# A change to a kernel

A Trainium2 kernel in Tile. Each change is traced through the code before it is run; then its result is given, and at the end why.

## The inputs

From the reference program:

~~~python
D_MODEL = 1024
BATCH = 1
SEQ = 1024
DEPTH = 1
CHUNK = 64
M_HEADS = 4
M_HEAD_DIM = D_MODEL // M_HEADS
M_WIDTH = M_HEADS * M_HEAD_DIM
CONV_K = 4
SGU_BLOCK = 128
SGU_GROUPS = 4
SGU_WIDTH = D_MODEL
SGU_GROUP_DIM = SGU_WIDTH // SGU_GROUPS
D_FF = 2816
PROJ_SIZES = (M_WIDTH, M_WIDTH, M_WIDTH, M_WIDTH, M_HEADS, M_HEADS, 2 * SGU_WIDTH, D_MODEL, D_MODEL)
N_PROJ = 4 * M_WIDTH + 2 * M_HEADS + 2 * SGU_WIDTH + 2 * D_MODEL
RMS_EPS = 1e-6
LN_EPS = 1e-5
kernel_name = "hybrid_mlstm_sgu_macaron_block"
_drawn_inputs = setup_inputs
def setup_inputs(seed: int = 0) -> dict:
    key = jax.random.key(seed)
    ks = jax.random.split(key, 20)
    L = DEPTH
    def nrm(k, shape, scale):
        return jax.random.normal(k, shape, jnp.float32) * scale
    return {
        'x': nrm(ks[0], (BATCH, SEQ, D_MODEL), 1.0),
        'ffn1_norm_g': 1.0 + nrm(ks[1], (L, D_MODEL), 0.05),
        'ffn1_w_in': nrm(ks[2], (L, D_MODEL, 2 * D_FF), D_MODEL ** -0.5),
        'ffn1_w_out': nrm(ks[3], (L, D_FF, D_MODEL), D_FF ** -0.5),
        'mix_norm_g': 1.0 + nrm(ks[4], (L, D_MODEL), 0.05),
        'w_mix_in': nrm(ks[5], (L, D_MODEL, N_PROJ), D_MODEL ** -0.5),
        'mlstm_conv_w': nrm(ks[6], (L, CONV_K, 2 * M_WIDTH), CONV_K ** -0.5),
        'mlstm_conv_b': nrm(ks[7], (L, 2 * M_WIDTH), 0.01),
        'mlstm_b_igate': nrm(ks[8], (L, M_HEADS), 0.1),
        'mlstm_b_fgate': jnp.linspace(3.0, 6.0, M_HEADS, dtype=jnp.float32) + nrm(ks[9], (L, M_HEADS), 0.1),
        'mlstm_head_norm_g': 1.0 + nrm(ks[10], (L, M_WIDTH), 0.05),
        'sgu_norm_g': 1.0 + nrm(ks[11], (L, SGU_WIDTH), 0.05),
        'sgu_norm_b': nrm(ks[12], (L, SGU_WIDTH), 0.01),
        'sgu_w_s': nrm(ks[13], (L, SGU_GROUPS, SGU_BLOCK, SGU_BLOCK), SGU_BLOCK ** -0.5),
        'sgu_b_s': 1.0 + nrm(ks[14], (L, SGU_GROUPS, SGU_BLOCK), 0.1),
        'w_mix_out': nrm(ks[15], (L, D_MODEL, D_MODEL), D_MODEL ** -0.5),
        'ffn2_norm_g': 1.0 + nrm(ks[16], (L, D_MODEL), 0.05),
        'ffn2_w_in': nrm(ks[17], (L, D_MODEL, 2 * D_FF), D_MODEL ** -0.5),
        'ffn2_w_out': nrm(ks[18], (L, D_FF, D_MODEL), D_FF ** -0.5),
        'final_norm_g': 1.0 + nrm(ks[19], (D_MODEL,), 0.05),
    }
def setup_inputs(seed=0):
    import zlib
    import numpy as np
    out = dict(_drawn_inputs(seed))
    spreads = {}
    factors = {'mlstm_conv_b': 8.0,
     'mlstm_b_igate': 64.0,
     'mlstm_head_norm_g': 4.565,
     'sgu_norm_g': 4.238,
     'sgu_norm_b': 31.478,
     'ffn2_norm_g': 3.236,
     'sgu_b_s': 2.774}
    for name, (base, spread) in spreads.items():
        noise = np.random.default_rng([zlib.crc32(name.encode()), seed]).standard_normal(out[name].shape)
        drawn = base * np.exp(spread * noise) if base else spread * noise
        out[name] = __import__('jax').numpy.asarray(drawn.astype(out[name].dtype))
    for name, factor in factors.items():
        out[name] = (out[name] * factor).astype(out[name].dtype)
    return out
~~~

## The kernel

This version passes the check below. Parts that the changes do not touch are left out, as marked.

~~~python
from contextlib import ExitStack
import concourse.bass as bass
import concourse.tile as tile
from concourse import mybir
from concourse.masks import make_identity
from concourse._compat import with_exitstack
F32 = mybir.dt.float32
F32R = mybir.dt.float32r
AF = mybir.ActivationFunctionType
ALU = mybir.AluOpType
P = 128
S = 1024
D = 1024
# ... lines 14 to 20 stand in the diff
NC = NH // CK
RMS_EPS = 1e-6
LN_EPS = 1e-5
@with_exitstack
def block_body(ctx, tc, x, ffn1_norm_g, ffn1_w_in, ffn1_w_out, mix_norm_g, w_mix_in, mlstm_conv_w,
               mlstm_conv_b, mlstm_b_igate, mlstm_b_fgate, mlstm_head_norm_g, sgu_norm_g, sgu_norm_b,
               sgu_w_s, sgu_b_s, w_mix_out, ffn2_norm_g, ffn2_w_in, ffn2_w_out, final_norm_g, out):
    nc = tc.nc
    V, A, PE, G = nc.vector, nc.scalar, nc.tensor, nc.gpsimd
    x = x[0]
# ... lines 31 to 39 stand in the diff
        for tag, b in bufs.items():
            psum[tag] = stack.enter_context(
                tc.tile_pool(name=f"{tag}{n}", bufs=b, space=bass.MemoryType.PSUM, reuse_waits="tile"))
# ... lines 43 to 51 stand in the diff
        ts = []
        for t in range(4):
            xt = bigp.tile([P, D], F32, tag="big", name="xtok")
            nc.sync.dma_start(out=xt, in_=x[h * NH + t * P:h * NH + (t + 1) * P, :])
            ts.append(xt)
        return ts
    tok = [load_tokens(0), None]
    warm = cst.tile([P, 1], F32, name="warm")
    G.memset(warm, 1.0)
    A.activation(out=warm, in_=warm, func=AF.Sqrt)
    ident = cst.tile([P, P], F32, name="ident")
    make_identity(nc, ident)
    ones = cst.tile([P, P], F32, name="ones")
    G.memset(ones, 1.0)
    rows = t512()[:, 0:P]
    at = 0
    col = {}
    for nm, src in (("g1", ffn1_norm_g), ("gm", mix_norm_g), ("g2", ffn2_norm_g), ("hg", mlstm_head_norm_g),
                    ("sg", sgu_norm_g), ("sb", sgu_norm_b), ("cb", mlstm_conv_b)):
        n = src.shape[-1] // P
        nc.sync.dma_start(out=rows[at:at + n, :], in_=src[0].rearrange("(a p) -> a p", p=P))
        col[nm] = at
        at += n
    for j in range(4):
        nc.sync.dma_start(out=rows[at:at + 16, :], in_=mlstm_conv_w[0, j].rearrange("(a p) -> a p", p=P))
        col["cw%d" % j] = at
        at += 16
    pt = psm()
    PE.transpose(out=pt[:, 0:P], in_=rows, identity=ident)
    par = cst.tile([P, P], F32, name="par")
# ... lines 82 to 88 stand in the diff
        raw = rawp.tile([P, n, nc_], F32, tag="raw", name="raw")
        rs = slice(ks[0] * P, (ks[0] + n) * P)
        nc.sync.dma_start(out=raw[:, 0:n, 0:2 * P],
                          in_=w_rows[rs, c0:c0 + 2 * P].rearrange("(k p) c -> p k c", p=P))
# ... lines 93 to 103 stand in the diff
        if todo:
            todo.pop(0)()
    def feature_pair(w_rows, c0, act, tag, kgroups=((0, 1, 2, 3), (4, 5, 6, 7)), ready=None, ts=slice(0, NH)):
        banks = [None, None]
        last = kgroups[-1][-1]
        first = kgroups[0][0]
        for ks in kgroups:
            w = ready.pop(0) if ready else load_unit(w_rows, ks, c0)
            for j in range(2):
                if banks[j] is None:
                    banks[j] = bank(tag)[:, ts]
                for i, k in enumerate(ks):
                    for pi, (a, b) in enumerate(PROD):
                        PE.matmul(out=banks[j], lhsT=w[:, a, i, j * P:(j + 1) * P], rhs=act[k][:, b, ts],
                                  start=(k == first and pi == 0), stop=(k == last and pi == 2))
        return banks
    def token_pair(w_rows, c0, act):
        banks = [None, None]
        for u, ks in enumerate(((0, 1, 2, 3), (4, 5, 6, 7))):
            w = load_unit(w_rows, ks, c0)
            for t in range(4):
                if banks[t // 2] is None:
                    banks[t // 2] = bank("mm")
                o = banks[t // 2][:, (t % 2) * 2 * P:(t % 2 + 1) * 2 * P]
                for i, k in enumerate(ks):
                    for pi, (a, b) in enumerate(PROD):
                        PE.matmul(out=o, lhsT=act[k][:, b, t * P:(t + 1) * P], rhs=w[:, a, i, :],
                                  start=(t % 2 == 0 and k == 0 and pi == 0),
                                  stop=(t % 2 == 1 and k == 7 and pi == 2), skip_group_check=True)
        return banks
    def token_pair_wide(w_rows, c0, extra, act):
        ws = [load_unit(w_rows, ks, c0, extra) for ks in ((0, 1, 2), (3, 4, 5), (6, 7))]
# ... lines 136 to 145 left out
    def split(src, dst):
        A.copy(out=dst[:, 0, :], in_=src)
        V.tensor_tensor(out=dst[:, 1, :], in0=src, in1=dst[:, 0, :].bitcast(F32), op=ALU.subtract)
    def newton(v, r, pool, n):
        t = pool.tile([P, n], F32, tag=f"nw{n}", name="nw")
        V.tensor_tensor(out=t, in0=r, in1=r, op=ALU.mult)
        V.tensor_tensor(out=t, in0=t, in1=v, op=ALU.mult)
        V.tensor_scalar(out=t, in0=t, scalar1=-0.5, scalar2=1.5, op0=ALU.mult, op1=ALU.add)
        V.tensor_tensor(out=r, in0=r, in1=t, op=ALU.mult)
    def split2(src, dst):
        A.copy(out=dst[:, 0], in_=src)
        V.tensor_tensor(out=dst[:, 1], in0=src, in1=dst[:, 0].bitcast(F32), op=ALU.subtract)
    class Stats:
        def __init__(self, n=4):
            self.acc, self.n = None, n
        def add(self, src):
            if self.acc is None:
                self.acc = sp.tile([P, NH], F32, tag="acc", name="acc", bufs=1)[:, 0:self.n * P]
                A.activation(out=self.acc, in_=src, func=AF.Square)
            else:
                sq = t512()[:, 0:self.n * P]
                A.activation(out=sq, in_=src, func=AF.Square)
                V.tensor_tensor(out=self.acc, in0=self.acc, in1=sq, op=ALU.add)
        def rstd(self):
            ps, n = psm(), self.n
            for t in range(n):
                PE.matmul(out=ps[:, t:t + 1], lhsT=self.acc[:, t * P:(t + 1) * P], rhs=ones[:, 0:1],
                          start=(t == 0), stop=(t == n - 1), skip_group_check=True)
            v = sp.tile([P, n], F32, tag=f"var{n}", name="var")
            V.tensor_scalar(out=v, in0=ps[:, 0:n], scalar1=1.0 / D, scalar2=RMS_EPS, op0=ALU.mult, op1=ALU.add)
            r = sp.tile([P, n], F32, tag=f"rstd{n}", name="rstd")
            A.activation(out=r, in_=v, func=AF.Sqrt)
            V.reciprocal(out=r, in_=r)
            newton(v, r, sp, n)
            return r
        def bcast(self):
            r = self.rstd()
            dg = t512()
            for t in range(4):
                V.tensor_scalar(out=dg[:, t * P:(t + 1) * P], in0=ident, scalar1=r[:, t:t + 1], scalar2=None,
# ... lines 186 to 192 stand in the diff
        res = [bigp.tile([P, 2, NH], F32R, tag="big", name="xn") for _ in range(KT)]
        def one(d):
            src = srcs[d]() if callable(srcs[d]) else srcs[d]
            t = t512()
            V.scalar_tensor_tensor(out=t, in0=src, scalar=pc(gname, d), in1=bc, op0=ALU.mult, op1=ALU.mult)
            split(t, res[d])
        for d in range(KT):
            if later:
                todo.append(lambda d=d: one(d))
# ... lines 202 to 272 stand in the diff
        Mp = pool("Mp", 8)
        qp = pool("qp", 1)
        xrp = pool("xrp", 2)
        prp = pool("prp", 2)
# ... lines 277 to 282 stand in the diff
        G.memset(v.bitcast(F32), 0.0)
        G.memset(v.bitcast(F32)[:, 0, :, HD:HD + 1], 1.0)
        halo = c1.tile([P, 16, 3], F32, name="halo")
        G.memset(halo, 0.0)
        Cst = [c1.tile([P, 2, HD + 2], F32, name=f"C{h}") for h in range(HEADS)]
        def gates(gT):
            f = gT[:, :, 4:8]
            sm = lambda n: ss.tile([P, NC, 4], F32, tag=n, name=n)
            u, z, z2, hh, mn = sm("u"), sm("z"), sm("z2"), sm("hh"), sm("mn")
            V.scalar_tensor_tensor(out=u, in0=f, scalar=-1.0, in1=f, op0=ALU.mult, op1=ALU.max)
            A.activation(out=u, in_=u, func=AF.Exp, scale=-1.0)
            V.tensor_scalar(out=z, in0=u, scalar1=2.0, scalar2=None, op0=ALU.add)
            V.reciprocal(out=z, in_=z)
            V.tensor_tensor(out=z, in0=z, in1=u, op=ALU.mult)
            V.tensor_tensor(out=z2, in0=z, in1=z, op=ALU.mult)
            V.tensor_scalar(out=hh, in0=z2, scalar1=1.0 / 13.0, scalar2=None, op0=ALU.mult)
            for n in (11.0, 9.0, 7.0, 5.0, 3.0):
                V.scalar_tensor_tensor(out=hh, in0=hh, scalar=1.0 / n, in1=z2, op0=ALU.add, op1=ALU.mult)
            V.scalar_tensor_tensor(out=hh, in0=hh, scalar=1.0, in1=z, op0=ALU.add, op1=ALU.mult)
            V.tensor_scalar(out=mn, in0=f, scalar1=0.0, scalar2=None, op0=ALU.min)
            V.scalar_tensor_tensor(out=mn, in0=hh, scalar=-2.0, in1=mn, op0=ALU.mult, op1=ALU.add)
            pl = psm()
            for c in range(NC):
                PE.transpose(out=pl[0:4, c * P:(c + 1) * P], in_=mn[:, c, :], identity=ident)
            lf = t512()
            A.copy(out=lf[0:4, :], in_=pl[0:4, :])
            pi_ = psm()
            for c in range(NC):
                PE.transpose(out=pi_[0:4, c * P:(c + 1) * P], in_=gT[:, c, 0:4], identity=ident)
            bl = t512()
# ... lines 313 to 350 left out
        def rsqrt(v, n, eps, scale=1.0):
            a = ss.tile([P, n], F32, tag=f"rs{n}", name="rs")
# ... lines 353 to 358 left out
        def sgu_v(xn):
            gz = [bigp.tile([P, D], F32, tag="big", name="gz") for _ in range(4)]
            stt = ss.tile([P, 4, 4, 6], F32, tag="stt", name="stt", bufs=1)
            gT = ss.tile([P, NC, 8], F32, tag="gT", name="gT")
            for c in range(4):
# ... lines 364 to 367 left out
                for t in range(4):
                    if c == 0:
                        V.tensor_tensor(out=gT[:, t, :], in0=b[t][:, 2 * P:2 * P + 8], in1=bif, op=ALU.add)
                        src = b[t][:, 0:2 * P]
                    else:
                        src = b[t // 2][:, (t % 2) * 2 * P:(t % 2 + 1) * 2 * P]
                    dst = gz[t][:, c * 2 * P:(c + 1) * 2 * P]
# ... lines 375 to 386 left out
        def sgu_mix(gz):
            Ms = []
            for ct in range(KT):
                ps = psm()
# ... lines 391 to 426 left out
        def mlstm(h, half, q, k, v, gt):
            rd, tk = gt
            bc = mbp.tile([P, 2, NH], F32, tag="mbc", name="mbc")
# ... lines 430 to 509 left out
            rs = rsqrt(vr, NC, LN_EPS)
# ... lines 511 to 515 left out
        def fillers(h, xn, Ms):
            Gt = []
            b = feature_pair(wmi, CO + h * HD, xn, "mm")
            for j in range(2):
                g = gp.tile([P, NH], F32, tag="G", name="G")
                A.activation(out=g, in_=b[j], func=AF.Sigmoid)
                Gt.append(g)
            for cb, fn in ((CGM, AF.Sigmoid), (CU, AF.Gelu), (CGS, AF.Sigmoid)):
                b = feature_pair(wmi, cb + h * HD, xn, "mm")
                for j in range(2):
                    t = t512()
                    A.activation(out=t, in_=b[j], func=fn)
                    dst = Gt[j] if cb == CGM else Ms[2 * h + j]
                    V.tensor_tensor(out=dst, in0=dst, in1=t, op=ALU.mult)
            return Gt
        def merge(h, num, Gt, Ms):
            for j in range(2):
                ph = psm()
                for c in range(NC):
                    PE.transpose(out=ph[:, c * P:(c + 1) * P], in_=num[:, c, j * P:(j + 1) * P], identity=ident)
                t = t512()
                V.scalar_tensor_tensor(out=t, in0=ph, scalar=pc("hg", 2 * h + j), in1=Gt[j], op0=ALU.mult, op1=ALU.mult)
                V.tensor_tensor(out=Ms[2 * h + j], in0=Ms[2 * h + j], in1=t, op=ALU.add)
        def mix_out(half, Ms):
            mh = []
            for ct in range(KT):
                mt = bigp.tile([P, 2, NH], F32R, tag="big", name="mh")
                split(Ms[ct], mt)
                mh.append(mt)
            st = Stats()
            for d in range(0, KT, 2):
# ... lines 547 to 572 stand in the diff
                num = mlstm(h, half, *cur, gt)
                Gt = fillers(h, xn, Ms)
                merge(h, num, Gt, Ms)
                if h + 1 < HEADS:
                    cur = qkv(h + 1, xn)
                if h == 0:
# ... lines 579 to 610 stand in the diff
                V.tensor_scalar(out=v, in0=v, scalar1=1.0 / D, scalar2=RMS_EPS, op0=ALU.mult, op1=ALU.add)
                r = sp.tile([P, 1], F32, tag="r1", name="r1", bufs=4)
                A.activation(out=r, in_=v, func=AF.Sqrt)
# ... lines 614 to 707 stand in the diff
_OUTS = [((1, 1024, 1024), 'float32')]
def kernel(**inputs):
    import numpy as _np
    import concourse.bacc as _bacc
    import concourse.tile as _tile
    from concourse import mybir as _mybir
    from concourse.bass_utils import run_bass_kernel_spmd as _run
    nc = _bacc.Bacc("TRN2", target_bir_lowering=False, num_devices=1)
    arrays, args = {}, []
    for name in _INS:
        a = _np.ascontiguousarray(inputs[name])
        arrays[f"in_{name}_dram"] = a
        args.append(nc.dram_tensor(f"in_{name}_dram", a.shape, _mybir.dt.from_np(a.dtype), kind="ExternalInput").ap())
    for i, (shape, dtype) in enumerate(_OUTS):
        args.append(nc.dram_tensor(f"out_{i}_dram", shape, _mybir.dt.from_np(_np.dtype(dtype)), kind="ExternalOutput").ap())
# ... lines 723 to 726 left out
~~~

## The check

Each version is built for the chip and then run in the instruction-level simulator with its race detector on. The run must end, and the outputs must be finite and agree with the reference within bounds. A version can fail by a data race, a semaphore race, a deadlock, NaN or inf, wrong values, a read of memory that it has not written, or a refusal by the build. The simulator fills memory that was never written with NaN and refuses most reads of bytes that still belong to an earlier tile. Tile gives a tile its slot at its first write; tiles of one tag take their slots in the order in which the code first writes them, while other ready work may be reordered; a deadlock over slots is found when the kernel is built.

## Change 1, to the kernel above

~~~diff
--- before.py
+++ after.py
@@ -14,7 +14,9 @@
 NH = 512
 KT = D // P
 DFF = 2816
-BLOCKS = [(0, 8), (8, 8), (16, 6)]
+NF = DFF // P
+BLOCKS = [(0, 3), (3, 3), (6, 3), (9, 3), (12, 3), (15, 3), (18, 2), (20, 2)]
+AHEAD = 5
 HEADS = 4
 HD = 256
 CK = 128
@@ -31,9 +33,8 @@
     out = out[0]
     cst = ctx.enter_context(tc.tile_pool(name="cst", bufs=1))
     rawp = ctx.enter_context(tc.tile_pool(name="rawp", bufs=3))
-    wp = ctx.enter_context(tc.tile_pool(name="wp", bufs=3))
     bigp = ctx.enter_context(tc.tile_pool(name="bigp", bufs=16))
-    tp = ctx.enter_context(tc.tile_pool(name="tp", bufs=5))
+    tps = []
     sp = ctx.enter_context(tc.tile_pool(name="sp", bufs=2))
     psum = {}
     def open_psum(stack, n, **bufs):
@@ -43,9 +44,12 @@
     def bank(tag):
         return psum[tag].tile([P, NH], F32, tag=tag, name=tag)
     f1 = ExitStack()
-    open_psum(f1, 1, mm=3, po=3, ml=2)
+    def open_temps(stack, n, bufs):
+        tps.append(stack.enter_context(tc.tile_pool(name=f"tp{n}", bufs=bufs, reuse_waits="tile")))
+    open_temps(f1, 1, 4)
+    open_psum(f1, 1, mm=6, ml=2)
     def t512():
-        return tp.tile([P, NH], F32, tag="t512", name="t512")
+        return tps[-1].tile([P, NH], F32, tag="t512", name="t512")
     def psm():
         return bank("ml")
     def load_tokens(h):
@@ -82,7 +86,7 @@
     V.tensor_copy(out=par, in_=pt[:, 0:P])
     def pc(nm, i):
         return par[:, col[nm] + i:col[nm] + i + 1]
-    xd = [[tc.dram_tile([P, KT, NH], F32, name=f"xd{s}{h}") for h in range(2)] for s in range(2)]
+    xd = [[[tc.dram_tile([P, NH], F32, name=f"xd{s}{h}{d}") for d in range(KT)] for h in range(2)] for s in range(3)]
     def load_unit(w_rows, ks, c0, extra=None):
         n = len(ks)
         nc_ = 2 * P if extra is None else 2 * P + extra[1]
@@ -93,11 +97,12 @@
         if extra is not None:
             nc.sync.dma_start(out=raw[:, 0:n, 2 * P:nc_],
                               in_=w_rows[rs, extra[0]:extra[0] + extra[1]].rearrange("(k p) c -> p k c", p=P))
-        w = wp.tile([P, 2, n, nc_], F32R, tag="w", name="w")
+        w = wpool[0].tile([P, 2, n, nc_], F32R, tag="w", name="w")
         A.copy(out=w[:, 0, 0:n, :], in_=raw[:, 0:n, :])
         V.tensor_tensor(out=w[:, 1, 0:n, :], in0=raw[:, 0:n, :], in1=w[:, 0, 0:n, :].bitcast(F32),
                         op=ALU.subtract)
         return w
+    wpool = [None]
     PROD = ((0, 0), (0, 1), (1, 0))
     todo = []
     def spread():
@@ -186,7 +191,7 @@
                                 op0=ALU.mult)
             ps = psm()
             PE.matmul(out=ps, lhsT=ones, rhs=dg, start=True, stop=True)
-            bc = sp.tile([P, NH], F32, tag="bc", name="bc", bufs=1)
+            bc = sp.tile([P, NH], F32, tag="bc", name="bc", bufs=2)
             A.copy(out=bc, in_=ps)
             return bc
     def normed(srcs, gname, bc, later=False):
@@ -202,71 +207,193 @@
             else:
                 one(d)
         return res
-    def ffn_in(w_in, f0, xn, hp, ready=None):
-        gb = feature_pair(w_in, f0 * P, xn, "mm", ready=ready)
-        sg = []
-        for j in range(2):
-            t = t512()
-            A.activation(out=t, in_=gb[j], func=AF.Silu)
-            sg.append(t)
-        ub = feature_pair(w_in, DFF + f0 * P, xn, "mm")
-        hs = []
-        for j in range(2):
-            hf = t512()
-            V.tensor_tensor(out=hf, in0=sg[j], in1=ub[j], op=ALU.mult)
-            h = hp.tile([P, 2, NH], F32R, tag="h", name="h")
-            split(hf, h)
-            hs.append(h)
-        return hs
-    def ffn(w_in, w_out, xn, xs, hp, final, hooks={}, ready=None, parts=1):
-        for bi, (f0, n) in enumerate(BLOCKS):
-            hs = []
-            for f in range(f0, f0 + n, 2):
-                hs += ffn_in(w_in, f, xn, hp, ready if f == 0 else None)
+    def evens(src):
+        return src[:, :, 0, :], src[:, :, 1, :]
+    class Ffn:
+        def __init__(self, stack, n, w_in, w_out):
+            pool = lambda nm, b: stack.enter_context(tc.tile_pool(name=nm + n, bufs=b, reuse_waits="tile"))
+            self.tx, self.hp, self.wp, self.sp_ = pool("tx", 12), pool("hp", 8), pool("fw", 4), pool("fs", 3)
+            self.cp = pool("cp", 6)
+            self.w_in, self.w_out = w_in, w_out
+            self.B = {}
+            self.early = {}
+        def c512(self):
+            return self.cp.tile([P, NH], F32, tag="c", name="c")
+        def raw(self, f, d, both):
+            r = rawp.tile([P, 4, 2, P], F32, tag="raw", name="raw")
+            rs = slice(d * NH, (d + 1) * NH)
+            for j in range(2 if both else 1):
+                nc.sync.dma_start(out=r[:, :, j, :], in_=self.w_in[rs, j * DFF + f * P:j * DFF + (f + 1) * P]
+                                  .rearrange("(k p) c -> p k c", p=P))
+            return r
+        def unit(self, src, n=4):
+            w = self.wp.tile([P, 2, n, P], F32R, tag="fw", name="fw")
+            A.copy(out=w[:, 0], in_=src)
+            V.tensor_tensor(out=w[:, 1], in0=src, in1=w[:, 0].bitcast(F32), op=ALU.subtract)
+            return w
+        def prod(self, bank, w, b, start, stop):
+            for i in range(4):
+                for pi, (x, y) in enumerate(PROD):
+                    PE.matmul(out=bank, lhsT=w[:, x, i, :], rhs=self.B[b][i][:, y, :],
+                              start=(start and i == 0 and pi == 0), stop=(stop and i == 3 and pi == 2),
+                              skip_group_check=True)
+        def combine(self, a, b, op):
+            s = self.sp_.tile([P, 4, P], F32, tag="s", name="s")
+            V.tensor_tensor(out=s, in0=a, in1=b, op=op)
+            return s
+        def first_product(self, f):
+            e = self.hp.tile([P, 2, NH], F32, tag="h", name="early")
+            r1, r2 = self.raw(f, 0, False), self.raw(f, 1, False)
+            w1, w2 = self.unit(r1[:, :, 0, :]), self.unit(r2[:, :, 0, :])
+            a = bank("mm")
+            self.prod(a, w1, "11", True, False)
+            A.copy(out=e[:, 0, :], in_=a)
+            self.prod(a, w2, "21", False, True)
+            A.activation(out=e[:, 1, :], in_=a, func=AF.Silu)
+            self.early[f] = e
+        def group(self, f):
+            r1, r2 = self.raw(f, 0, True), self.raw(f, 1, True)
+            a11, a21 = evens(r1)
+            a12, a22 = evens(r2)
+            e = self.early.pop(f, None)
+            if e is None:
+                w = self.unit(a11)
+                a = bank("mm")
+                self.prod(a, w, "11", True, False)
+                p1 = self.c512()
+                A.copy(out=p1, in_=a)
+            else:
+                p1 = e[:, 0, :]
+            s1 = self.combine(a21, a22, ALU.add)
+            s2 = self.combine(s1, a11, ALU.subtract)
+            w = self.unit(s2)
+            b = bank("mm")
+            self.prod(b, w, "t2", True, True)
+            u2 = self.c512()
+            V.tensor_tensor(out=u2, in0=b, in1=p1, op=ALU.add)
+            if e is None:
+                w = self.unit(a12)
+                self.prod(a, w, "21", False, True)
+                sg1 = self.c512()
+                A.activation(out=sg1, in_=a, func=AF.Silu)
+            else:
+                sg1 = e[:, 1, :]
+            yield
+            s3 = self.combine(a11, a21, ALU.subtract)
+            w = self.unit(s3)
+            b = bank("mm")
+            self.prod(b, w, "t3", True, True)
+            u3 = self.c512()
+            V.tensor_tensor(out=u3, in0=b, in1=u2, op=ALU.add)
+            w = self.unit(s1)
+            d = bank("mm")
+            self.prod(d, w, "t1", True, False)
+            c22 = self.c512()
+            V.tensor_tensor(out=c22, in0=d, in1=u3, op=ALU.add)
+            w = self.unit(a22)
+            b = bank("mm")
+            self.prod(b, w, "t4", True, True)
+            V.tensor_tensor(out=u3, in0=b, in1=u3, op=ALU.add)
+            h1 = self.hp.tile([P, 2, NH], F32R, tag="h", name="h")
+            V.tensor_tensor(out=u3, in0=u3, in1=sg1, op=ALU.mult)
+            split(u3, h1)
+            s4 = self.combine(a12, s2, ALU.subtract)
+            w = self.unit(s4)
+            self.prod(d, w, "22", False, True)
+            V.tensor_tensor(out=u2, in0=d, in1=u2, op=ALU.add)
+            A.activation(out=u2, in_=u2, func=AF.Silu)
+            h2 = self.hp.tile([P, 2, NH], F32R, tag="h", name="h")
+            V.tensor_tensor(out=c22, in0=c22, in1=u2, op=ALU.mult)
+            split(c22, h2)
+            self.hs.append((h1, h2))
+            yield
+        def down(self, f0, n, hs, src, dst):
+            for d in range(0, KT, 2):
+                raw = rawp.tile([P, n, 2 * P], F32, tag="raw", name="raw")
+                nc.sync.dma_start(out=raw, in_=self.w_out[f0 * P:(f0 + n) * P, d * P:(d + 2) * P]
+                                  .rearrange("(k p) c -> p k c", p=P))
+                for j in range(2):
+                    w = self.unit(raw[:, :, j * P:(j + 1) * P], n)
+                    for t in range(2):
+                        xt = self.c512()
+                        G.dma_start(out=xt, in_=src[t][d + j])
+                        o = self.down_mm(w, n, [h[t] for h in hs], slice(0, NH))
+                        V.scalar_tensor_tensor(out=xt, in0=o, scalar=0.5, in1=xt, op0=ALU.mult, op1=ALU.add)
+                        G.dma_start(out=dst[t][d + j], in_=xt)
                 spread()
-                spread()
-            if bi in hooks:
-                hooks[bi]()
-            last = bi == len(BLOCKS) - 1
-            np_ = parts if last else 1
-            kg = tuple(tuple(range(a, min(a + 4, n))) for a in range(0, n, 4))
-            for part in range(np_):
-                ts = slice(part * NH // np_, (part + 1) * NH // np_)
-                for d in range(0, KT, 2):
-                    ob = feature_pair(w_out[f0 * P:(f0 + n) * P, :], d * P, hs, "po", kg, ts=ts)
+        def down_mm(self, w, n, hs, ts):
+            o = bank("mm")[:, ts]
+            for i in range(n):
+                for pi, (x, y) in enumerate(PROD):
+                    PE.matmul(out=o, lhsT=w[:, x, i, :], rhs=hs[i][:, y, ts], start=(i == 0 and pi == 0),
+                              stop=(i == n - 1 and pi == 2))
+            return o
+        def last(self, f0, n, hs, src, final, parts, hook):
+            ws = []
+            for d in range(0, KT, 2):
+                raw = rawp.tile([P, n, 2 * P], F32, tag="raw", name="raw")
+                nc.sync.dma_start(out=raw, in_=self.w_out[f0 * P:(f0 + n) * P, d * P:(d + 2) * P]
+                                  .rearrange("(k p) c -> p k c", p=P))
+                for j in range(2):
+                    w = self.tx.tile([P, 2, n, P], F32R, tag="tx", name="wl")
+                    A.copy(out=w[:, 0], in_=raw[:, :, j * P:(j + 1) * P])
+                    V.tensor_tensor(out=w[:, 1], in0=raw[:, :, j * P:(j + 1) * P], in1=w[:, 0].bitcast(F32),
+                                    op=ALU.subtract)
+                    ws.append(w)
+            for t in range(2):
+                xl = []
+                for part in range(parts[t]):
+                    ts = slice(part * NH // parts[t], (part + 1) * NH // parts[t])
+                    for d in range(KT):
+                        if part == 0:
+                            if d % 2 == 0:
+                                xl.append(self.tx.tile([P, 2, NH], F32, tag="tx", name="xl"))
+                            G.dma_start(out=xl[-1][:, d % 2, :], in_=src[t][d])
+                        o = self.down_mm(ws[d], n, [h[t] for h in hs], ts)
+                        xt = xl[d // 2][:, d % 2, ts]
+                        V.scalar_tensor_tensor(out=xt, in0=o, scalar=0.5, in1=xt, op0=ALU.mult, op1=ALU.add)
+                        final(t, d, part, xt)
+                        spread()
+                hook(t, [xl[d // 2][:, d % 2, :] for d in range(KT)])
+        def run(self, src, final, parts, hook):
+            self.hs = []
+            blocks = list(BLOCKS)
+            pend = None
+            for bi, (f0, n) in enumerate(blocks):
+                for f in range(f0, f0 + n):
+                    g = self.group(f)
+                    next(g)
+                    if pend is not None:
+                        self.down(*pend)
+                        pend = None
+                    next(g)
                     spread()
-                    for j in range(2):
-                        xt = xs[d + j][:, ts]
-                        V.scalar_tensor_tensor(out=xt, in0=ob[j], scalar=0.5, in1=xt, op0=ALU.mult, op1=ALU.add)
-                        if last:
-                            final(d + j, part, xt)
+                hs, self.hs = self.hs, []
+                if bi < len(blocks) - 1:
+                    pend = (f0, n, hs, src if bi == 0 else xd[2], xd[2])
+                else:
+                    self.last(f0, n, hs, xd[2], final, parts, hook)
+        def operands(self, i, get):
+            b12, b22 = get(0, i, 1), get(1, i, 1)
+            def put(key, src):
+                pool, tag = (self.tx, "tx") if key in ("t1", "t2", "t3") else (bigp, "big")
+                t = pool.tile([P, 2, NH], F32R, tag=tag, name="b")
+                split(src, t)
+                self.B.setdefault(key, []).append(t)
+            t3 = self.c512()
+            V.tensor_tensor(out=t3, in0=b22, in1=b12, op=ALU.subtract)
+            put("t3", t3)
+            b11 = get(0, i, 0)
+            V.tensor_tensor(out=b12, in0=b12, in1=b11, op=ALU.subtract)
+            put("t1", b12)
+            V.tensor_tensor(out=t3, in0=b22, in1=b12, op=ALU.subtract)
+            put("t2", t3)
+            b21 = get(1, i, 0)
+            V.tensor_tensor(out=b21, in0=b21, in1=t3, op=ALU.subtract)
+            put("22", b22)
+            put("t4", b21)
     wmi = w_mix_in[0]
     CQ, CK_, CV, CO, CI, CU, CZV, CGM, CGS = 0, 1024, 2048, 3072, 4096, 4104, 5128, 6152, 7176
-    wsT = cst.tile([P, 4, P], F32, name="wsT")
-    t1 = cst.tile([P, KT, P], F32, name="t1")
-    future = cst.tile([P, P], F32, name="future")
-    bif = cst.tile([P, 8], F32, name="bif")
-    nc.sync.dma_start(out=bif[:, 0:4], in_=mlstm_b_igate[0].partition_broadcast(P))
-    nc.sync.dma_start(out=bif[:, 4:8], in_=mlstm_b_fgate[0].partition_broadcast(P))
-    def setup():
-        wraw = t512()
-        nc.sync.dma_start(out=wraw.rearrange("p (g s) -> p g s", g=4), in_=sgu_w_s[0].rearrange("g t s -> t g s"))
-        ps = psm()
-        for g in range(4):
-            PE.transpose(out=ps[:, g * P:(g + 1) * P], in_=wraw[:, g * P:(g + 1) * P], identity=ident)
-        V.tensor_copy(out=wsT.rearrange("p g t -> p (g t)"), in_=ps)
-        G.memset(wsT[64:P, :, 0:64], 0.0)
-        bsb = t512()
-        nc.sync.dma_start(out=bsb, in_=sgu_b_s[0].rearrange("g t -> (g t)").partition_broadcast(P))
-        ps = psm()
-        PE.matmul(out=ps, lhsT=ones, rhs=wsT.rearrange("p g t -> p (g t)"), start=True, stop=True)
-        for ct in range(KT):
-            g = ct // 2
-            V.scalar_tensor_tensor(out=t1[:, ct, :], in0=ps[:, g * P:(g + 1) * P], scalar=pc("sb", ct),
-                                   in1=bsb[:, g * P:(g + 1) * P], op0=ALU.mult, op1=ALU.add)
-        G.memset(future, 0.0)
-        G.affine_select(out=future, in_=future, compare_op=ALU.is_ge, fill=1e30, base=0, pattern=[[1, P]],
-                        channel_multiplier=-1)
     def mix(mx, xnm):
         pool = lambda n, b: mx.enter_context(tc.tile_pool(name=n, bufs=b, reuse_waits="tile"))
         c1 = pool("mc", 1)
@@ -277,6 +404,32 @@
         mbp = pool("mbp", 1)
         gp = pool("gp", 2)
         ss = pool("ss", 1)
+        wpool[0] = pool("wp", 3)
+        wsT = c1.tile([P, 4, P], F32, name="wsT")
+        t1 = c1.tile([P, KT, P], F32, name="t1")
+        future = c1.tile([P, P], F32, name="future")
+        bif = c1.tile([P, 8], F32, name="bif")
+        nc.sync.dma_start(out=bif[:, 0:4], in_=mlstm_b_igate[0].partition_broadcast(P))
+        nc.sync.dma_start(out=bif[:, 4:8], in_=mlstm_b_fgate[0].partition_broadcast(P))
+        def setup():
+            wraw = t512()
+            nc.sync.dma_start(out=wraw.rearrange("p (g s) -> p g s", g=4), in_=sgu_w_s[0].rearrange("g t s -> t g s"))
+            ps = psm()
+            for g in range(4):
+                PE.transpose(out=ps[:, g * P:(g + 1) * P], in_=wraw[:, g * P:(g + 1) * P], identity=ident)
+            V.tensor_copy(out=wsT.rearrange("p g t -> p (g t)"), in_=ps)
+            G.memset(wsT[64:P, :, 0:64], 0.0)
+            bsb = t512()
+            nc.sync.dma_start(out=bsb, in_=sgu_b_s[0].rearrange("g t -> (g t)").partition_broadcast(P))
+            ps = psm()
+            PE.matmul(out=ps, lhsT=ones, rhs=wsT.rearrange("p g t -> p (g t)"), start=True, stop=True)
+            for ct in range(KT):
+                g = ct // 2
+                V.scalar_tensor_tensor(out=t1[:, ct, :], in0=ps[:, g * P:(g + 1) * P], scalar=pc("sb", ct),
+                                       in1=bsb[:, g * P:(g + 1) * P], op0=ALU.mult, op1=ALU.add)
+            G.memset(future, 0.0)
+            G.affine_select(out=future, in_=future, compare_op=ALU.is_ge, fill=1e30, base=0, pattern=[[1, P]],
+                            channel_multiplier=-1)
         mcar = c1.tile([4, 1], F32, name="mcar")
         G.memset(mcar, 0.0)
         v = c1.tile([P, 2, NC, HD + 2], F32R, name="v")
@@ -547,26 +700,28 @@
                 b = feature_pair(w_mix_out[0], d * P, mh, "po")
                 for j in range(2):
                     xr = xrp.tile([P, NH], F32, tag="xr", name="xr")
-                    nc.sync.dma_start(out=xr, in_=xd[0][half][:, d + j, :])
+                    nc.sync.dma_start(out=xr, in_=xd[0][half][d + j])
                     V.tensor_tensor(out=xr, in0=b[j], in1=xr, op=ALU.add)
-                    nc.sync.dma_start(out=xd[1][half][:, d + j, :], in_=xr)
+                    nc.sync.dma_start(out=xd[1][half][d + j], in_=xr)
                     st.add(xr)
             return st.bcast()
         def reload(dram):
             def ld(d):
                 t = xrp.tile([P, NH], F32, tag="xr", name="xr")
-                nc.sync.dma_start(out=t, in_=dram[:, d, :])
+                nc.sync.dma_start(out=t, in_=dram[d])
                 return t
             return [lambda d=d: ld(d) for d in range(KT)]
         xn2 = [None, None]
+        bcs = []
         prev = None
         for half in range(2):
             xn = xnm[half]
             if half == 0:
+                setup()
                 gz, gt = sgu_v(xn)
             cur = qkv(0, xn)
             if half == 1:
-                bc2 = mix_out(0, prev)
+                bcs.append(mix_out(0, prev))
                 gz, gt = sgu_v(xn)
             Ms = sgu_mix(gz)
             for h in range(HEADS):
@@ -579,32 +734,23 @@
                     if half == 0:
                         xnm[1] = normed(reload(xd[0][1]), "gm", xnm[1])
                     else:
-                        xn2[0] = normed(reload(xd[1][0]), "g2", bc2)
+                        xn2[0] = normed(reload(xd[1][0]), "g2", bcs[0])
             prev = Ms
-        xn2[1] = mix_out(1, prev)
-        return xn2
+        bcs.append(mix_out(1, prev))
+        return xn2[0], bcs
     with f1:
-        xp = f1.enter_context(tc.tile_pool(name="x1p", bufs=16, reuse_waits="tile"))
-        hp = f1.enter_context(tc.tile_pool(name="h1p", bufs=9, reuse_waits="tile"))
-        xs = [[], []]
-        xns = [[], []]
+        ffn1 = Ffn(f1, "1", ffn1_w_in[0], ffn1_w_out[0])
         st2 = [Stats(), Stats()]
-        def transposed(h, d):
-            ps = psm()
-            for t in range(4):
-                PE.transpose(out=ps[:, t * P:(t + 1) * P], in_=tok[h][t][:, d * P:(d + 1) * P], identity=ident)
-            xt = xp.tile([P, NH], F32, tag="x", name="x")
-            V.tensor_copy(out=xt, in_=ps)
-            xs[h].append(xt)
-            return xt
-        def first():
-            dg = sp.tile([P, NH], F32, tag="bc", name="dg", bufs=1)
-            ready = []
+        dgs = []
+        xns = []
+        xnm = [None, None]
+        def scales(h):
+            dg = sp.tile([P, NH], F32, tag="bc", name="dg", bufs=2)
             for t in range(4):
                 ssq = sp.tile([P, 2], F32, tag="ssq", name="ssq", bufs=4)
                 for i in range(2):
                     junk = t512()
-                    A.activation(out=junk, in_=tok[0][t][:, i * NH:(i + 1) * NH], func=AF.Square,
+                    A.activation(out=junk, in_=tok[h][t][:, i * NH:(i + 1) * NH], func=AF.Square,
                                  accum_out=ssq[:, i:i + 1])
                 v = sp.tile([P, 1], F32, tag="v1", name="v1", bufs=4)
                 V.tensor_tensor(out=v, in0=ssq[:, 0:1], in1=ssq[:, 1:2], op=ALU.add)
@@ -614,94 +760,103 @@
                 V.reciprocal(out=r, in_=r)
                 newton(v, r, sp, 1)
                 V.tensor_scalar(out=dg[:, t * P:(t + 1) * P], in0=ident, scalar1=r, scalar2=None, op0=ALU.mult)
-            for d in range(KT):
-                ps = bank("po" if d % 2 else "ml")
-                for t in range(4):
-                    PE.matmul(out=ps[:, t * P:(t + 1) * P], lhsT=tok[0][t][:, d * P:(d + 1) * P],
-                              rhs=dg[:, t * P:(t + 1) * P], start=(t == 0), stop=(t == 3), skip_group_check=True)
-                xt = bigp.tile([P, 2, NH], F32R, tag="big", name="xn")
-                A.activation(out=xt[:, 0, :], in_=ps, func=AF.Copy, scale=pc("g1", d))
-                V.scalar_tensor_tensor(out=xt[:, 1, :], in0=ps, scalar=pc("g1", d), in1=xt[:, 0, :].bitcast(F32),
-                                       op0=ALU.mult, op1=ALU.subtract)
-                xns[0].append(xt)
-                if d in (0, 4):
-                    ready.append(load_unit(ffn1_w_in[0], range(d, d + 4), 0))
-            for d in range(KT):
-                todo.append(lambda d=d: transposed(0, d))
-            return ready
-        def second():
-            st = Stats()
-            tok[1] = load_tokens(1)
-            def step(d):
-                st.add(transposed(1, d))
-            for d in range(KT):
-                todo.append(lambda d=d: step(d))
-            todo.append(lambda: xns[1].extend(normed(xs[1], "g1", st.bcast(), True)))
-        def fin1(h):
-            def f(d, part, xt):
-                st2[h].add(xt)
-                nc.sync.dma_start(out=xd[0][h][:, d, :], in_=xt)
-            return f
-        xnm = [None, None]
-        bcs = [None, None]
-        def third():
-            setup()
-            xnm[0] = normed(xs[0], "gm", bcs[0], True)
-        ready = first()
-        ffn(ffn1_w_in[0], ffn1_w_out[0], xns[0], xs[0], hp, fin1(0), {0: second}, ready)
-        bcs[0] = st2[0].bcast()
-        ffn(ffn1_w_in[0], ffn1_w_out[0], xns[1], xs[1], hp, fin1(1), {0: third})
-        xnm[1] = st2[1].bcast()
+            dgs.append(dg)
+        def scaled(h, d):
+            ps = psm()
+            for t in range(4):
+                PE.matmul(out=ps[:, t * P:(t + 1) * P], lhsT=tok[h][t][:, d * P:(d + 1) * P],
+                          rhs=dgs[h][:, t * P:(t + 1) * P], start=(t == 0), stop=(t == 3), skip_group_check=True)
+            return ps
+        def residual(h, d):
+            ps = psm()
+            for t in range(4):
+                PE.transpose(out=ps[:, t * P:(t + 1) * P], in_=tok[h][t][:, d * P:(d + 1) * P], identity=ident)
+            xt = t512()
+            V.tensor_copy(out=xt, in_=ps)
+            G.dma_start(out=xd[1][h][d], in_=xt)
+        def get(j, i, t):
+            b = ffn1.c512()
+            A.activation(out=b, in_=scaled(t, 4 * j + i), func=AF.Copy, scale=pc("g1", 4 * j + i))
+            return b
+        scales(0)
+        for d in range(KT):
+            ps = scaled(0, d)
+            xt = bigp.tile([P, 2, NH], F32R, tag="big", name="xn")
+            A.activation(out=xt[:, 0, :], in_=ps, func=AF.Copy, scale=pc("g1", d))
+            V.scalar_tensor_tensor(out=xt[:, 1, :], in0=ps, scalar=pc("g1", d), in1=xt[:, 0, :].bitcast(F32),
+                                   op0=ALU.mult, op1=ALU.subtract)
+            xns.append(xt)
+        ffn1.B["11"], ffn1.B["21"] = xns[:4], xns[4:]
+        tok[1] = load_tokens(1)
+        ffn1.first_product(0)
+        scales(1)
+        for i in range(4):
+            ffn1.first_product(i + 1)
+            for d in (2 * i, 2 * i + 1):
+                residual(0, d)
+                residual(1, d)
+            ffn1.operands(i, get)
+        def fin1(t, d, part, xt):
+            st2[t].add(xt)
+            G.dma_start(out=xd[0][t][d], in_=xt)
+        def hook1(t, xs):
+            if t == 0:
+                xnm[0] = normed(xs, "gm", st2[0].bcast(), True)
+            else:
+                while todo:
+                    spread()
+                xnm[1] = st2[1].bcast()
+        ffn1.run(xd[1], fin1, (1, 1), hook1)
     with ExitStack() as mx:
         open_psum(mx, 2, mm=3, po=2, ml=3)
-        xn2 = mix(mx, xnm)
+        open_temps(mx, 2, 5)
+        xn2, bcs = mix(mx, xnm)
     with ExitStack() as f2:
-        open_psum(f2, 3, mm=3, po=3, ml=2)
-        xp = f2.enter_context(tc.tile_pool(name="x2p", bufs=16, reuse_waits="tile"))
-        hp = f2.enter_context(tc.tile_pool(name="h2p", bufs=9, reuse_waits="tile"))
-        xs = [[], []]
-        for h in range(2):
-            for d in range(KT):
-                xt = xp.tile([P, NH], F32, tag="x", name="x")
-                nc.sync.dma_start(out=xt, in_=xd[1][h][:, d, :])
-                xs[h].append(xt)
-        def fourth():
-            xn2[1] = normed(xs[1], "g2", xn2[1], True)
-        fg = []
-        def fifth():
-            fg.append(bigp.tile([P, D], F32, tag="big", name="fg"))
-            nc.sync.dma_start(out=fg[0], in_=final_norm_g.partition_broadcast(P))
-        def fin2(h, parts):
-            n = 4 // parts
-            sts = [Stats(n) for _ in range(parts)]
-            ys = []
-            def f(d, part, xt):
-                sts[part].add(xt)
-                ps = psm()
+        open_psum(f2, 3, mm=6, ml=2)
+        open_temps(f2, 3, 4)
+        ffn2 = Ffn(f2, "2", ffn2_w_in[0], ffn2_w_out[0])
+        ffn2.B["11"], ffn2.B["21"] = xn2[:4], xn2[4:]
+        def get2(j, i, t):
+            b = ffn2.c512()
+            d = 4 * j + i
+            G.dma_start(out=b, in_=xd[1][t][d])
+            V.scalar_tensor_tensor(out=b, in0=b, scalar=pc("g2", d), in1=bcs[t], op0=ALU.mult, op1=ALU.mult)
+            return b
+        ffn2.first_product(0)
+        for i in range(4):
+            ffn2.first_product(i + 1)
+            ffn2.operands(i, get2)
+        PARTS = (1, 2)
+        sts = [[Stats(4 // p) for _ in range(p)] for p in PARTS]
+        fg = bigp.tile([P, D], F32, tag="big", name="fg")
+        nc.sync.dma_start(out=fg, in_=final_norm_g.partition_broadcast(P))
+        ys = []
+        def fin2(h, d, part, xt):
+            n = 4 // PARTS[h]
+            sts[h][part].add(xt)
+            ps = psm()
+            for t in range(n):
+                PE.transpose(out=ps[:, t * P:(t + 1) * P], in_=xt[:, t * P:(t + 1) * P], identity=ident)
+            if d % 2 == 0:
+                ys.append(bigp.tile([P, n, 2 * P], F32, tag="big", name="y"))
+            V.tensor_tensor(out=ys[-1][:, :, (d % 2) * P:(d % 2 + 1) * P],
+                            in0=ps[:, 0:n * P].rearrange("p (t c) -> p t c", c=P),
+                            in1=fg[:, None, d * P:(d + 1) * P].to_broadcast([P, n, P]), op=ALU.mult)
+            if d < KT - 1:
+                return
+            r = sts[h][part].rstd()
+            t0 = h * NH + part * n * P
+            ov = out[t0:t0 + n * P, :].rearrange("(t p) c -> p t c", p=P)
+            for i in range(4):
+                y = ys.pop(0)
                 for t in range(n):
-                    PE.transpose(out=ps[:, t * P:(t + 1) * P], in_=xt[:, t * P:(t + 1) * P], identity=ident)
-                if d % 2 == 0:
-                    ys.append(bigp.tile([P, n, 2 * P], F32, tag="big", name="y"))
-                V.tensor_tensor(out=ys[-1][:, :, (d % 2) * P:(d % 2 + 1) * P],
-                                in0=ps[:, 0:n * P].rearrange("p (t c) -> p t c", c=P),
-                                in1=fg[0][:, None, d * P:(d + 1) * P].to_broadcast([P, n, P]), op=ALU.mult)
-                if d < KT - 1:
-                    return
-                r = sts[part].rstd()
-                t0 = h * NH + part * n * P
-                ov = out[t0:t0 + n * P, :].rearrange("(t p) c -> p t c", p=P)
-                for i in range(4):
-                    y = ys.pop(0)
-                    for t in range(n):
-                        if t == n - 1:
-                            A.activation(out=y[:, t, :], in_=y[:, t, :], func=AF.Copy, scale=r[:, t:t + 1])
-                        else:
-                            V.tensor_scalar(out=y[:, t, :], in0=y[:, t, :], scalar1=r[:, t:t + 1], scalar2=None,
-                                            op0=ALU.mult)
-                    nc.sync.dma_start(out=ov[:, :, i * 2 * P:(i + 1) * 2 * P], in_=y)
-            return f
-        ffn(ffn2_w_in[0], ffn2_w_out[0], xn2[0], xs[0], hp, fin2(0, 1), {0: fourth, 2: fifth})
-        ffn(ffn2_w_in[0], ffn2_w_out[0], xn2[1], xs[1], hp, fin2(1, 2), parts=2)
+                    if t == n - 1:
+                        A.activation(out=y[:, t, :], in_=y[:, t, :], func=AF.Copy, scale=r[:, t:t + 1])
+                    else:
+                        V.tensor_scalar(out=y[:, t, :], in0=y[:, t, :], scalar1=r[:, t:t + 1], scalar2=None,
+                                        op0=ALU.mult)
+                nc.sync.dma_start(out=ov[:, :, i * 2 * P:(i + 1) * 2 * P], in_=y)
+        ffn2.run(xd[1], fin2, PARTS, lambda t, xs: None)
 _INS = ['x', 'ffn1_norm_g', 'ffn1_w_in', 'ffn1_w_out', 'mix_norm_g', 'w_mix_in', 'mlstm_conv_w', 'mlstm_conv_b',
         'mlstm_b_igate', 'mlstm_b_fgate', 'mlstm_head_norm_g', 'sgu_norm_g', 'sgu_norm_b', 'sgu_w_s', 'sgu_b_s',
         'w_mix_out', 'ffn2_norm_g', 'ffn2_w_in', 'ffn2_w_out', 'final_norm_g']
~~~

### Trace

1. The diff, hunk by hunk.
- Constants: `BLOCKS` becomes eight entries of 3 or 2; `NF` and `AHEAD` are added.
- Pools: global `wp` and `tp` go; `tps` is a stack of t512 pools (4, 5, 4 buffers).
- PSUM: FFN phases go from mm=3, po=3, ml=2 to mm=6, ml=2.
- `xd`: three sets of per-d DRAM tiles `[P, NH]`.
- `load_unit` uses `wpool[0]`, filled in `mix`; tag `bc` has two buffers.
- Class `Ffn`: tags tx (12), h (8), fw (4), s (3), c (6), plus `raw` and `big`; a seven-product scheme over both token halves.
- `mix`: `setup` and its constants move inside; `bcs` list; `xn2[0]` plus `bcs` returned.
- FFN1 driver: `scales`, `scaled`, `residual`, `get`, `first_product`, `operands`, `fin1`, `hook1`.
- FFN2 driver: `get2`, `PARTS = (1, 2)`, `fin2`.

2. Blocks. 6 × 3 + 2 × 2 = 22 = 2816 / 128, with starts 0, 3, 6, 9, 12, 15, 18, 20. This covers every f once. `AHEAD` is not read in the printed lines.

3. Algebra. With p1 = A11·B11, t1 = b12 − b11, t2 = b22 − t1, t3 = b22 − b12, t4 = b21 − t2, s1 = a21 + a22, s2 = s1 − a11, s3 = a11 − a21, s4 = a12 − s2: u2 = s2·t2 + p1, u3 = s3·t3 + u2. The outputs are p1 + a12·b21 (C11); u3 + a22·t4 (C21); u3 + s1·t1 (C22); u2 + s1·t1 + s4·b22 (C12). These are the Winograd forms. Here the code indexes the weight's contraction half as r1 (d=0) and r2 (d=1), and its gate/up columns as j=0/1. So a11 is gate with the first K half, a12 gate with the second, a21 and a22 up. h1 multiplies C21 by silu(C11), which is half 0; h2 multiplies C22 by silu(C12), half 1. The values agree.

4. Partial bank reads. `self.prod(a, w1, "11", True, False)` is followed by `A.copy(out=e[:, 0, :], in_=a)`, and then more products into the same bank with start False. The has_written bits stay set, and the Trainium skill allows a synchronised read in mid-accumulation. Tile orders the copy against the later products. Closed.

5. SBUF in the FFN1 phase, in bytes per partition: rawp 3 × 4096 = 12288; bigp 16 × 4096 = 65536; cst 3 × 512 + 32 = 1568; sp acc 2048, bc 4096 and small tags about 832, 6976 together; tp 8192; tx 49152; hp 32768; fw 16384; fs 6144; cp 12288. The sum is 211296. The Trainium skill's SBUF page gives about 208 KiB usable, so about 1,500 bytes remain on printed tags. PSUM is 6 + 2 = 8 banks. The mix phase has tiles in left-out lines, so its total cannot be formed.

6. Tag `big` in the start of FFN1, 16 slots. `tok = [load_tokens(0), None]` first-writes four `[P, D]` tiles. The loop over `scaled(0, d)` first-writes eight `xn` tiles, kept as `ffn1.B["11"], ffn1.B["21"]`. `tok[1] = load_tokens(1)` writes four more. 4 + 8 + 4 = 16: the tag is full.
The xn tiles are read by `self.prod` up to group 21, so none returns early.

7. Next `big` request: which tile is it? In `operands(0, get)`, the keys "t1", "t2", "t3" go to tx, and `put("22", b22)` goes to `bigp`, tag `big`: tile 17. It needs a tok tile released. When is that? Each tok tile is read by `scaled(h, d)` for d = 4j + i, and the last ones, d = 3 and d = 7, are made by `get` inside `operands(3, get)`. So all eight tok tiles live until i = 3. Can the four gets of i = 3 run ahead of the waiting `put("22")` of i = 0? That depends on tag `c`.

8. Tag `c`, 6 slots, first written in code order. For each i the order is b12, b22, t3, b11, b21.
- i = 0: b12 is last read in computing t2 (`in0=b22, in1=b12`) and goes back; t3 goes back after `put("t2", t3)` and the b21 subtraction; b11 after the b12 subtraction. b22 is read by `put("22", b22)` and b21 by `put("t4", b21)`; both of these wait for `big`. Two slots stay held.
- i = 1: b12, b22, t3 take the held count to 5, b11 to 6; b11 goes back after the subtraction, b21 gets a slot. b12, t3, b11 return. Held: four.
- i = 2: b12 is the fifth, b22 the sixth. t3 needs a seventh. b12 cannot return before t2, which reads the value of b12 − b11, and b11 comes after t3 in the tag. The b22/b21 tiles of i = 0 and 1 wait for `big`.

9. Is there another way out? The `c` tiles of i = 3 come after those of i = 2 in the tag, so `get(0, 3, 1)` cannot write its tile, and the matmuls of `scaled` for it may run but release nothing further of tok: `get(0, 3, 0)` and the d = 7 gets still need `ml` banks, of which there are two, each drained only by the copy into a `c` tile. `first_product` uses h, fw, mm, raw and no `c`. `residual` uses t512 and `ml` only; it finishes its reads or stops with them, and releases no tok tile before i = 3. The cycle stands: "22" of i = 0 → tok slot → gets of i = 3 → `c` slot → "22" of i = 0.

10. Remaining places: `last` for FFN1. tx holds 8 `wl` tiles and 4 `xl` of t = 0, 12 in all. `hook1` queues `normed(xs, "gm", ..., True)`, whose readers run from `spread()` in the t = 1 loop. The first new `xl` needs old `xl[0]` free, so one(0) and one(1); but one(1) takes its t512 after the t512 `sq` of `st2[1].add` at d = 1, which reads the new `xl`. This is a second cycle by tag order, later in the kernel.

11. Tag `h`: five early tiles plus h pairs. After group 2: six h tiles plus e3, e4, eight in all, and `down(*pend)` runs between the halves of group 3 before its h1. That closes. FFN2's `operands` starts with eight xn2 tiles in `big`, leaving eight slots for "22" and "t4" of four i once the mix tiles finish; `get2` reads DRAM, so the cycle of step 9 has no counterpart there.

12. Ranking. The cycle over `big` and `c` in FFN1's `operands` comes first and is forced by the slot counts on every schedule that keeps tag order; the `tx`/t512 cycle would follow. No value or space fault was found ahead of them. The build is expected to find that slots can never be freed: a deadlock.

Verdict before the run: it deadlocks (chance of passing: 4 in 100).

### Result

The version deadlocked.

~~~text
DeadlockException: Deadlock detected!
Tile b_535 (needed by I-536, InstTensorCopy from kernel.py::152) is waiting for a slot of tag 'big' of pool 'bigp' (bufs=16); all of that tag's slots are held by xn_249, xn_257, xn_265, xn_273, xn_281, xn_289, xn_297, xn_305, xtok_308, xtok_310, xtok_312, xtok_314, xtok_76, xtok_78, xtok_80, xtok_82.
Tile c_743 (needed by I-744, InstTensorTensor from kernel.py::384) is waiting for a slot of tag 'c' (without tag= or offset=, a tile's tag is its name) of pool 'cp1' (bufs=6); all of that tag's slots are held by c_500, c_527, c_618, c_645, c_729, c_736.
Tile ml_815 (needed by I-816, InstMatmult from kernel.py::773) is waiting for a slot of tag 'ml' (without tag= or offset=, a tile's tag is its name) of pool 'ml1' (bufs=2); all of that tag's slots are held by ml_749, ml_764.
Tile s_1033 (needed by I-1034, InstTensorTensor from kernel.py::242) is waiting for a slot of tag 's' (without tag= or offset=, a tile's tag is its name) of pool 'fs1' (bufs=3); all of that tag's slots are held by s_1011, s_1013, s_982.
Tile fw_984 (needed by I-985, InstTensorCopy from kernel.py::231) is waiting for a slot of tag 'fw' (without tag= or offset=, a tile's tag is its name) of pool 'fw1' (bufs=4); all of that tag's slots are held by fw_905, fw_925, fw_943, fw_961.
Tile raw_1118 (needed by I-1119, InstDMACopy from kernel.py::226) is waiting for a slot of tag 'raw' (without tag= or offset=, a tile's tag is its name) of pool 'rawp' (bufs=3); all of that tag's slots are held by raw_1005, raw_1008, raw_1115.
If the tiles on a line above must be live at the same time, raise bufs= for their tag or give some of them another tag.
  line 878, in kernel: with _tile.TileContext(nc) as tc:
~~~

## Trying a fix

Steps 6 to 9 found it: `b_535` is tile 17 of tag `big`, `c_743` is the `t3` of i = 2, and `ml_815` is a residual behind `ml_749` and `ml_764`. Half 0 can come from `xns`, freeing `tok`. Step 10's `tx` cycle needs mending too.

~~~diff
--- before.py
+++ after.py
@@ -777,5 +777,9 @@
         def get(j, i, t):
             b = ffn1.c512()
-            A.activation(out=b, in_=scaled(t, 4 * j + i), func=AF.Copy, scale=pc("g1", 4 * j + i))
+            if t == 0:
+                xt = xns[4 * j + i]
+                V.tensor_tensor(out=b, in0=xt[:, 0, :].bitcast(F32), in1=xt[:, 1, :].bitcast(F32), op=ALU.add)
+            else:
+                A.activation(out=b, in_=scaled(t, 4 * j + i), func=AF.Copy, scale=pc("g1", 4 * j + i))
             return b
         scales(0)
@@ -802,5 +806,5 @@
         def hook1(t, xs):
             if t == 0:
-                xnm[0] = normed(xs, "gm", st2[0].bcast(), True)
+                xnm[0] = normed(xs, "gm", st2[0].bcast())
             else:
                 while todo:
~~~

At i = 2 only `b12` and `b22` take `ml`, so the last residuals run and free `tok[0]`: four `big` slots for i = 0 and 1. At i = 3 two `c` slots serve the last reads of `tok[1]`. Emitting `normed` before t = 1 puts its t512 tiles ahead of `sq`. No buffer is added, and high plus low restores the value closely. The mix phase's space rests on left-out lines and remains the chief risk. Chance of passing: 77 in 100.

The patched version passed the check.

The pass confirms that the patch cures the fault, though not on a chip; the seven products stay. "Step 10's `tx` cycle needs mending too" is false: with one part, `down_mm` at t = 1 reads `ws[0]` without needing an `xl`, and its slot then serves the new `xl`. The second edit is unneeded, and gives up spreading `normed` through that loop. No run tested either edit alone.

## Why change 1 failed

A tile takes its slot at its first write, in tag order, and keeps it until its last read or write; where a loop's outputs need the slots of its own sources, the last reads of enough sources must therefore be able to run while those outputs wait. The kernel before the change obeyed this: `transposed` moved every column of a token half into the separate pool `x1p`, and the second half's eight `xn` tiles came only after all of those reads.

On a chip. The build stops while the instructions are being ordered, so no program exists and nothing reaches a chip.

The trace in hindsight. Steps 6 to 9 decided it: the count "4 + 8 + 4 = 16" and the seventh `c` tile hold. Step 9 is false in one detail: the matmuls of `scaled` for `get(0, 3, 1)` cannot run, because `ml_815`, a residual tile written before theirs in the tag, already waits for a bank.

Step 10 is false in "The first new `xl` needs old `xl[0]` free" and in "This is a second cycle by tag order". Its count of 12 holds, but eight of those tiles are `wl`. With `parts` at (1, 1), each `wl` has its last read in a t = 1 matmul that needs only `h` tiles and an `mm` bank, so its slot can go to a new `xl`. Step 12's "the `tx`/t512 cycle would follow" falls with it.

The pass of the patched version also bears out steps 3, 4 and 11 in the simulator, since the formulas and the tile sizes stay as they were, and that the FFN1 space of step 5 fits. Step 5 formed no total for the mix phase, whose lines are partly left out; the pass shows that this phase fits too.

To carry over. When a loop converts tiles of a full pool into new tiles of the same tag, find the trip of each old tile's last read: a layout read whole until the final trip frees nothing for the first trip's writes, and a small staging tag can then close the cycle, if the final trip's reads wait for its slots, directly or through another tag.
